# A change to a kernel

A Trainium2 kernel in raw Bass. Each change is traced through the code before it is run; then its result is given, and at the end why.

## The inputs

From the reference program:

~~~python
D_MODEL = 1024
BATCH = 1
SEQ = 512
DEPTH = 1
CHUNK = 64
Q_BLOCK = 128
CONV_DIM = D_MODEL // 2
CONV_WIDTH = 3
N_HEADS = 8
NOPE_DIM = 64
ROPE_DIM = 32
V_DIM = 64
Q_LORA = 384
KV_LORA = 256
ROPE_THETA = 10000.0
D_FF = 2816
PLE_DIM = 256
EPS = 1e-6
QK_DIM = NOPE_DIM + ROPE_DIM
SPLIT_SIZES = (CONV_DIM, CONV_DIM, CONV_DIM, Q_LORA, KV_LORA, ROPE_DIM, D_MODEL, D_MODEL)
N_IN = CONV_DIM * 3 + Q_LORA + KV_LORA + ROPE_DIM + 2 * D_MODEL
DEPTH_2 = 2
N_MIXERS = 3
EXPAND = 2
D_INNER = EXPAND * D_MODEL
GLA_HEADS = 4
GLA_DK = D_MODEL // GLA_HEADS
GLA_DV = D_INNER // GLA_HEADS
GLA_RANK = 16
GLA_GATE_NORM = 16.0
GLA_CHUNK = 64
DSA_HEADS = 16
DSA_HEAD_DIM = D_INNER // DSA_HEADS
IDX_HEADS = 8
IDX_DIM = 64
TOPK_MAX = 256
ATTN_SCALE = DSA_HEAD_DIM ** -0.5
INDEX_SCALE = (IDX_HEADS ** -0.5) * (IDX_DIM ** -0.5)
CONV_WIDTH_2 = 31
ROPE_THETA_2 = 500000.0
DSA_ROT_DIM = DSA_HEAD_DIM // 4
IDX_ROT_DIM = IDX_DIM // 4
ALPHA = (2 * DEPTH_2) ** 0.25
NORM_EPS = 1e-5
def setup_inputs(seed=0):
    out = dict(first_inputs(seed))
    for name, value in second_inputs(seed + 1).items():
        if name != "x":
            out[name + "_2"] = value
    return out
def setup_inputs(seed=0):
    import zlib
    import numpy as np
    out = dict(_drawn_inputs(seed))
    spreads = {}
    factors = {'g_q_lat': 8.0,
     'g_kv_lat': 7.359,
     'b_ffn_conv': 7.149,
     'gla_b_a_2': 7.194,
     'gla_gn_g_2': 8.0}
    for name, (base, spread) in spreads.items():
        noise = np.random.default_rng([zlib.crc32(name.encode()), seed]).standard_normal(out[name].shape)
        drawn = base * np.exp(spread * noise) if base else spread * noise
        out[name] = __import__('jax').numpy.asarray(drawn.astype(out[name].dtype))
    for name, factor in factors.items():
        out[name] = (out[name] * factor).astype(out[name].dtype)
    return out
~~~

## The kernel

This version passes the check below. Parts that the changes do not touch are left out, as marked.

~~~python
import numpy as np
from contextlib import ExitStack
import concourse.bass as bass
from concourse import mybir
F32 = mybir.dt.float32
F32R = mybir.dt.float32r
I32 = mybir.dt.int32
U32 = mybir.dt.uint32
ACT = mybir.ActivationFunctionType
ALU = mybir.AluOpType
P = 128
T = 512
QT = T // P
D = 1024
KD = D // P
# ... lines 16 to 27 left out
GH, GDK, GDV, GRANK = 4, 256, 512, 16
# ... lines 29 to 45 left out
U0 = {}
_n = 0
for _name, _count in STAGES:
    U0[_name] = _n
# ... lines 50 to 52 left out
RAW = 4
SLOTS = 2
# ... lines 55 to 85 left out
def index_groups():
    parts = ((0, 3), (3, 6), (6, KD))
# ... lines 88 to 125 left out
class Steps:
    def __init__(self, sem, names, n=1):
        self.sem, self.names, self.n = sem, names, n
# ... lines 129 to 132 left out
    def at(self, name, i=0):
        return i * self.per + (self.credit + self.names.index(name) + 1)
    def done(self, ins, name):
        assert self.names[self.next] == name, (self.names[self.next], name)
        self.next = (self.next + 1) % self.per
        ins.then_inc(self.sem, 1)
GLA_BANK = [(4, 0), (5, 0), (6, 0), (5, T - P)]
GLA_PIECES = (0, 1, 3, 2)
GLA_PACK = [sum(T - P * m for m in range(j)) for j in range(QT)]
GLA_AT = sum(T - P * m for m in range(QT))
GLA_SET = T + GLA_AT
def build(nc, ins, out):
    ctx = ExitStack()
    with ctx:
        def sb(name, shape, dt):
            return ctx.enter_context(nc.sbuf_tensor(name, shape, dt))
        def sem(name):
            return ctx.enter_context(nc.semaphore(name))
        raw = sb("raw", [P, RAW, 8 * P], F32)
        w_hi = sb("w_hi", [P, SLOTS, 8, P], F32R)
        w_lo = sb("w_lo", [P, SLOTS, 8, P], F32R)
        op_hi = sb("op_hi", [P, KD, T], F32R)
        op_lo = sb("op_lo", [P, KD, T], F32R)
# ... lines 156 to 160 left out
        r2 = sb("r2", [P, 32 * T], F32R)
# ... lines 162 to 167 left out
        ps = [ctx.enter_context(nc.psum_tensor(f"bank{b}", [P, T], F32)) for b in range(8)]
# ... lines 169 to 175 left out
        def pair(at, n, x=r2):
# ... lines 177 to 185 left out
        av = r2[:, 24 * T:32 * T].rearrange("p (k n c) -> p k n c", k=QT, n=NH)
        av_parts = r2[:, 24 * T:32 * T].rearrange("p (k a c n) -> p k a c n", k=QT, a=NH // 2, c=4)
        av_hi, av_lo = av_parts[:, :, :, 0:4:3], av_parts[:, :, :, 1:3]
        def by_head(x):
            return x.rearrange("p (a b n) -> p a b n", b=2, n=VD)
        ya_hi, ya_lo = pair(8, 4)
        mix_hi, mix_lo = pair(16, 8)
        f_hi, f_lo = pair(0, HJ)
# ... lines 194 to 199 stand in the diff
        ga_hi, ga_lo = pair(22, 5)
        x2_hi, x2_lo = pair(0, 8)
        def oz_hi(n):
            return op_hi[:, n] if n < KD else x2_hi[:, n - KD]
        def oz_lo(n):
            return op_lo[:, n] if n < KD else x2_lo[:, n - KD]
# ... lines 206 to 209 left out
        ki_hi, ki_lo = op_hi[:, 4], op_lo[:, 4]
        def qi_both(x):
            return (op_lo if x % 2 else op_hi)[:, x // 2]
        half_rows = (slice(0, ID), slice(ID, 2 * ID))
# ... lines 214 to 235 left out
        krows = (slice(64, 128), slice(0, 64))
        rrows = (slice(0, 32), slice(64, 96))
        orows = (slice(0, 64), slice(64, 128))
# ... lines 239 to 249 left out
        key_hi, key_lo = ga_hi[:, 0:2], ga_lo[:, 0:2]
        query_hi, query_lo = [x[:, 2:5].rearrange("p k t -> p (k t)")[:, 0:GLA_AT] for x in (ga_hi, ga_lo)]
# ... lines 252 to 260 left out
        landed = [sem(f"landed{r}") for r in range(RAW)]
        hi_ready = sem("hi_ready")
        half_hi, half_ready = sem("half_hi"), sem("half_ready")
        split_ready = sem("split_ready")
        unit_done = sem("unit_done")
        gain_in, p_in, pos_in = sem("gain_in"), sem("p_in"), sem("pos_in")
        x_in = [sem(f"x_in{n}") for n in range(KD // 2)]
        x_first = sem("x_first")
        cst_in, out_sem = sem("cst_in"), sem("out_sem")
# ... lines 270 to 275 stand in the diff
        def stage(name, n, act, dve, pe):
            S[name] = {"act": Steps(sem(f"act_{name}"), act, n), "dve": Steps(sem(f"dve_{name}"), dve, n),
                       "pe": Steps(sem(f"pe_{name}"), pe, n)}
        M8 = range(KD)
        stage("start", 1,
              [f"{a}{m}" for m in M8 for a in ("hi", "sq")] + ["sqrt", "sin", "abs"],
              [f"{a}{m}" for m in M8 for a in ("lo", "acc") if (a, m) != ("acc", 0)]
# ... lines 283 to 301 left out
        stage("res1", 1, ["e0", "sqrt", "e1", "hi0", "e2", "e3", "hi1"]
# ... lines 303 to 307 left out
        for half in (0, 1):
# ... lines 309 to 315 left out
            else:
                stage("down1", 1, [f"sq{m}" for m in M8],
                      ["f0", "f1", "v1"] + [f"{a}{m}" for m in range(2, KD - 2) for a in "fv"] + [f"f{KD - 2}", f"v{KD - 2}", f"f{KD - 1}", f"v{KD - 1}"], [])
        def res_pairs(first, later):
            return [x for m in range(0, KD, 2) for x in [f"{a}{m + n}" for n in range(2) for a in first] + [f"{later}{m}", f"{later}{m + 1}"]]
        stage("res2", 1, ["e4", "sqrt", "e5", "hi0", "e6", "e7", "hi1", "k0", "k1"] + res_pairs(["hi"], "k")[4:],
              ["rs"] + res_pairs(["sc", "h"], "lo"), ["e4", "sum", "e5", "root", "e6"])
        stage("ple1", 1, ["g0", "g1", "sq0", "g2", "sq1", "g3", "sq2", "sq3"] + [f"{a}{m}" for m in range(4, KD) for a in ("g", "sq")],
# ... lines 324 to 333 stand in the diff
            return gla_names(p, *[f"x{b}k{j}" for j in range(QT)], *[f"x{b}q{j}" for j in range(QT)])
        def gla_scan_dve(b, p):
            return gla_names(p, f"sgl{b}", f"ne{b}", f"po{b}")
        def gla_queries_dve(b, p):
            return gla_names(p, *[f"m{b}q{j}" for j in range(1, QT)], f"l{b}q")
# ... lines 339 to 346 left out
        for p in range(GH):
# ... lines 348 to 364 left out
            elif inner:
# ... lines 366 to 370 left out
            OUT, Y = [f"o{b}" for b in GLA_BLOCKS], [f"y{m}" for m in M8 if m % 2 == 0]
# ... lines 372 to 374 left out
            elif inner:
# ... lines 376 to 379 left out
        def ln_stage(name):
            stage(name, 1, ["ph0", "ph1", "s2n"] + [f"sq{m}" for m in range(5)] + ["sq5", "e0", "sq6", "e1", "sq7", "e2", "e3", "e4", "sqrt", "e5", "hi0", "e6", "hi1", "e7",
# ... lines 382 to 385 left out
                  + [x for m in M8 for x in [f"lo{m}"] + ([f"a{m + 2}", f"b{m + 2}"] if m < KD - 2 else [])],
                  ["y0", "y2", "row", "part", "y4", "y6", "e0", "e1", "total", "e2", "e4", "squares", "e5", "mean", "root", "e6"])
        def ple_stage(name, t):
# ... lines 389 to 394 left out
            else:
                stage(name, 1, [f"g{m}" for m in M8], [f"{a}{m}" for m in M8 for a in ("e", "h")], [])
# ... lines 397 to 404 left out
        for g, (n, first, end, tiles) in enumerate(index_groups()):
# ... lines 406 to 424 left out
        ORDER = ["start", "lat", "attn", "mix", "wo", "res1", "up0", "rope", "down0", "up1", "down1", "res2",
                 "ple1", "res3", "gla_a", "gla", "ln1", "ple2", "idx", "dsa", "ln2", "ple3"]
# ... lines 427 to 442 left out
        def enter(eng, who, name, others=("act", "dve", "pe"), after=None):
# ... lines 444 to 448 left out
            eng.sem_inc(mine.sem, mine.credit)
# ... lines 450 to 455 left out
        def _(sp):
            def load(u, r):
                sp.dma_start(raw[:, r, :], ins["weights"][bass.ds(u, 1)].rearrange("a p n -> (a p) n")).then_inc(landed[r], 16)
            def load_attn(name, r):
                if name[0] == "c":
                    load_from(U0["attn"] + int(name[1:]) + NH, r)
                    return
                if name[0] == "h":
                    u = U0["attn"] + int(name[1:])
                    sp.dma_start(raw[:, r, 0:3 * P], ins["weights"][u, :, 0:3 * P]).then_inc(landed[r], 16)
                    if int(name[1:]) % 2 == 0:
                        for b in range(2):
                            o = VD * (1 - b)
                            head = ins["weights"][u + b, :, 3 * P:5 * P].rearrange("p (k n) -> p k n", k=2)
                            keys = raw[:, r, 3 * P:5 * P].rearrange("p (k n) -> p k n", k=2)
                            sp.dma_start(keys[:, :, o:o + VD], head[:, :, o:o + VD]).then_inc(keys_in, 16)
                    return
                heads = ins["weights"][U0["attn"]:U0["attn"] + NH].rearrange("(a b) p n -> p b a n", b=2)
                for b in range(2):
                    o = (3 + int(name[1])) * P + b * VD
                    sp.dma_start(raw[:, r, 0:T].rearrange("p (a b n) -> p b a n", b=2, n=VD)[:, b], heads[:, b, :, o:o + VD]).then_inc(v_in[int(name[1])], 16)
            def load_dsa(u, name, r):
                n = int(name[1:].partition("c")[0])
                u0 = U0["dsa"] - 1
                if name[0] == "z":
                    load_from(u0 + n, r)
                elif name[0] == "p":
                    load_from(u0 + n + (DH if n < DH // 2 + 2 else DH + KD), r)
                else:
                    c = int(name[3:])
                    first = u0 + 2 * n + (DH + DH // 2 + 2 if c < 2 else 2 * DH + KD)
                    o = c % 2 * 4 * P
                    sp.dma_start(raw[:, r, :].rearrange("p (a n) -> p a n", a=2),
# ... lines 489 to 494 stand in the diff
                sp.dma_start(blocks[:, :, ID:ID + IH], ins["weights"][weights].rearrange("p (k n) -> p k n", n=P)[:, :, 0:IH]).then_inc(wi_in, 16)
                sp.wait_ge(wi_in, 16)
                sp.dma_start(blocks[:, :, 0:ID], ins["weights"][keys].rearrange("p (k n) -> p k n", n=P)[:, :, 0:ID]).then_inc(landed[r], 16)
            n = LOADS
            load_from(0, 0)
            sp.dma_start(h[:, 0], ins["x"][0]).then_inc(x_first, 16)
            sp.dma_start(gain[:, :], ins["gains"]).then_inc(gain_in, 16)
            sp.dma_start(h[:, 1], ins["x"][1]).then_inc(x_in[0], 16)
            load_from(1, 1)
            for k in range(1, KD // 2):
                sp.dma_start(h[:, 2 * k:2 * k + 2], ins["x"][2 * k:2 * k + 2].rearrange("k p t -> p k t")).then_inc(x_in[k], 16)
            sp.dma_start(cst[:, :], ins["consts"]).then_inc(cst_in, 16)
            for u in range(2, RAW):
                load_from(u, u)
            for i, name in enumerate(("positions", "positions_2")):
                sp.dma_start(rope_cos[:, i].bitcast(I32), ins[name].broadcast_to([P, T])).then_inc(pos_in, 16)
            def load_gla(name, r):
# ... lines 512 to 515 left out
                load_from(U0["gla"] - 2 + 16 * p + at, r)
# ... lines 517 to 519 left out
            rounds = keys_unit // RAW
            gla_first, gla_rounds = U0["gla"] // RAW, U0["ln1"] // RAW
            for u in range(RAW, first * RAW):
                sp.wait_ge(split_ready, u - RAW + 1)
                if u < U0["attn"]:
                    load_from(u, u % RAW)
                elif u < U0["mix"]:
                    load_attn(ATTN_UNITS[u - U0["attn"]], u % RAW)
                elif u < U0["mix"] + 6:
                    load_from(U0["mix"] - 2 + first_columns[u - U0["mix"]], u % RAW)
                else:
                    load_from(u - 2, u % RAW)
            def load_rounds(first, rounds, ahead=2):
                with sp.Fori(first, rounds) as k:
                    for r in range(RAW):
                        sp.wait_ge(split_ready, k * RAW + (r - RAW + 1))
                        load(k * RAW + (r - ahead), r)
# ... lines 537 to 543 stand in the diff
            load_round(U0["res2"] // RAW)
            low_round = gla_low_unit // RAW
            load_rounds(U0["res2"] // RAW + 1, low_round)
            for k in range(low_round, gla_first):
                load_round(k)
            for u in range(gla_first * RAW, gla_rounds * RAW):
                sp.wait_ge(split_ready, u - RAW + 1)
                load_gla(GLA_UNITS[u - U0["gla"]], u % RAW)
            load_rounds(gla_rounds, rounds)
            for u in range(rounds * RAW, n):
                sp.wait_ge(split_ready, u - RAW + 1)
                if u == keys_unit:
                    load_index_keys(u % RAW)
                elif U0["dsa"] <= u < U0["ln2"]:
                    load_dsa(u, DSA_UNITS[u - U0["dsa"]], u % RAW)
                else:
                    load_from(u - (1 if u >= U0["ln2"] else 2), u % RAW)
            end = S[ORDER[-1]]
            for m in M8:
                sp.wait_ge(end["dve"].sem, end["dve"].at(f"h{m}"))
                sp.dma_start(out[m], h[:, m]).then_inc(out_sem, 16)
            for who in ("act", "dve", "pe"):
                sp.wait_ge(end[who].sem, end[who].total)
            sp.wait_ge(out_sem, 16 * KD)
        @block.gpsimd
        def _(pool):
# ... lines 570 to 572 left out
            def missing(u):
                return sum(x % RAW == u % RAW and u > x for x in values)
            convs = [attn_unit(f"c{n}") for n in range(3 * JC)]
            def split_half(u, r):
                s, n = r % SLOTS, sorted(convs).index(u) + 1
                pool.wait_ge(unit_done, u - (SLOTS - 1))
                hi, lo = [w[:, s].rearrange("p k n -> p (k n)")[:, 0:4 * P] for w in (w_hi, w_lo)]
                pool.sem_inc(pool_held, 1)
# ... lines 581 to 597 stand in the diff
                    pool.wait_ge(v_in[values.index(u)], 32)
                    split(u, r, True, T)
                else:
                    pool.wait_ge(landed[r], 16 * (u // RAW + 1 - missing(u)))
                    if u in convs:
                        split_half(u, r)
# ... lines 604 to 613 stand in the diff
        @block.tensor
        def _(pe):
            def split_mm(o, ah, al, bh, bl, start, stop, skip=False):
                pe.matmul(o, ah, bh, start=start, stop=False, skip_group_check=skip)
                pe.matmul(o, ah, bl, start=False, stop=False, skip_group_check=skip)
                return pe.matmul(o, al, bh, start=False, stop=stop, skip_group_check=skip)
            def blocks(o, s, kbs, xh, xl, stop=True, start=True):
                for n, (kb, k) in enumerate(kbs):
                    mm = split_mm(o, w_hi[:, s, kb], w_lo[:, s, kb], xh[:, k], xl[:, k],
                                  start and n == 0, stop and n == len(kbs) - 1)
                return mm
            def unit(u, parity, bank, xh=op_hi, xl=op_lo):
                pe.wait_ge(split_ready, u + 1)
                blocks(ps[bank][:, :], parity, [(k, k) for k in range(8)], xh, xl).then_inc(unit_done, 1)
# ... lines 628 to 635 left out
            def column_sum(bank, x, first, last):
                for t in range(QT):
                    mm = pe.matmul(ps[bank][:, t:t + 1], x[:, t * P:(t + 1) * P], ones[:, 0:1], start=first and t == 0, stop=last,
                                   skip_group_check=True)
# ... lines 640 to 644 left out
            def blockwise(u0, before, units=range(4)):
                d = S[before]["dve"]
                for c in units:
                    pe.wait_ge(split_ready, u0 + c + 1)
                    for kk in range(2):
                        k = 2 * c + kk
                        pe.wait_ge(d.sem, d.at(f"lo{k}"))
                        for m in range(4):
                            mm = split_mm(ps[m][:, :], w_hi[:, (u0 + c) % 2, 4 * kk + m], w_lo[:, (u0 + c) % 2, 4 * kk + m],
                                          op_hi[:, k], op_lo[:, k], k == 0, k == KD - 1)
# ... lines 655 to 663 left out
            pe.wait_ge(split_ready, u + 5)
            blocks(ps[5][:, :], 0, [(k, k) for k in range(6)], op_hi, op_lo, stop=False)
            pe.wait_ge(d.sem, d.at("acc2"))
            z.done(row_sum(4, 0, acc), "sum_q")
            blocks(ps[5][:, :], 0, [(k, k) for k in range(6, KD)], op_hi, op_lo, start=False).then_inc(unit_done, 1)
            pe.wait_ge(d.sem, d.at("rs_q"))
            z.done(row(ps[7], ln_column(3)), "root_q")
            pe.wait_ge(split_ready, u + 6)
            blocks(ps[6][:, :], 1, [(k, k) for k in range(4)], op_hi, op_lo, stop=False)
            pe.wait_ge(d.sem, d.at("acc4"))
            z.done(row_sum(4, 0, fx[:, 9, :]), "sum_kv")
            blocks(ps[6][:, :], 1, [(k, k) for k in range(4, 6)], op_hi, op_lo, start=False, stop=False)
            pe.wait_ge(d.sem, d.at("rs_kv"))
            z.done(row(ps[4], ln_column(4)), "root_kv")
            blocks(ps[6][:, :], 1, [(k, k) for k in range(6, KD)], op_hi, op_lo, start=False).then_inc(unit_done, 1)
            lat_d = d
            a, d, z = enter(pe, "pe", "attn", ())
            def conv_unit(n, first, end):
# ... lines 682 to 689 left out
                if first == 4:
                    pe.wait_ge(split_ready, u + 1)
# ... lines 692 to 699 left out
            def mix_gate(n, first, end):
                u = U0["mix"] + n
                if first == 0:
                    pe.wait_ge(split_ready, u + 1)
# ... lines 704 to 710 left out
            def mla_query(n):
# ... lines 712 to 714 left out
                pe.wait_ge(split_ready, u + 1)
# ... lines 716 to 724 left out
            def mla_keys(n):
# ... lines 726 to 728 left out
                blocks(ps[0][:, :], attn_unit(f"h{n}") % 2, [(3 + k, k) for k in range(2)], kvn_hi, kvn_lo).then_inc(unit_done, 1)
# ... lines 730 to 765 left out
            for k in range(2):
                u = attn_unit(f"V{k}")
                pe.wait_ge(split_ready, u + 1)
# ... lines 769 to 814 left out
            def mix_out(u, s, m):
                pe.wait_ge(split_ready, u + 1)
                blocks(ps[4 * m + 2][:, :], s, [(k, k) for k in range(4)], ya_hi, ya_lo)
                blocks(ps[4 * m + 3][:, :], s, [(4 + k, k) for k in range(4)], ob_hi, ob_lo).then_inc(unit_done, 1)
# ... lines 819 to 842 left out
            pe.wait_ge(split_ready, u + 1)
            blocks(ps[0][:, :], u % 2, early, mix_hi, mix_lo, stop=False)
            pe.wait_ge(split_ready, u + 2)
            blocks(ps[1][:, :], (u + 1) % 2, early[:4], mix_hi, mix_lo, stop=False)
            pe.wait_ge(mix_d.sem, mix_d.at("lob", mix_last))
            blocks(ps[0][:, :], u % 2, late, mix_hi, mix_lo, start=False).then_inc(unit_done, 1)
            blocks(ps[1][:, :], (u + 1) % 2, early[4:] + late, mix_hi, mix_lo, start=False).then_inc(unit_done, 1)
            for m in range(2, KD):
                u = U0["wo"] + m
                pe.wait_ge(split_ready, u + 1)
# ... lines 853 to 866 left out
            pe.wait_ge(split_ready, U0["res1"] + 1)
# ... lines 868 to 880 left out
            for c in range(4):
                s = (u + c) % 2
                pe.wait_ge(split_ready, u + c + 1)
# ... lines 884 to 897 left out
            pe.wait_ge(split_ready, u + 1)
            pe.wait_ge(a.sem, a.at(f"sq{KD - 2}"))
            blocks(ps[4][:, :], u % 2, [(k, k) for k in range(3)], op_hi, op_lo, stop=False)
            for n, x in enumerate((acc, fx[:, 11, :])):
# ... lines 902 to 905 left out
                for t in range(QT):
                    mm = pe.matmul(ps[5][:, t:t + 1], x[:, t * P:(t + 1) * P], ones[:, 0:1], start=n == 0 and t == 0, stop=n == 1,
                                   skip_group_check=True)
            z.done(mm, "sum2")
            blocks(ps[4][:, :], u % 2, [(k, k) for k in range(3, 6)], op_hi, op_lo, stop=False, start=False)
            pe.wait_ge(d.sem, d.at("rs2"))
            z.done(row(ps[6], ln_column(3)), "row2")
            blocks(ps[4][:, :], u % 2, [(k, k) for k in range(6, KD)], op_hi, op_lo, start=False).then_inc(unit_done, 1)
            res1_a = a
            for half in (0, 1):
# ... lines 916 to 918 left out
                if half:
                    for n in range(2):
                        unit(u + n, (u + n) % 2, 4 + n)
                    with pe.Fori(0, (HJ - 1) // 2) as i:
# ... lines 923 to 941 left out
                pe.wait_ge(up_d.sem, up_d.at("lo", HJ - 2))
                a, d, z = enter(pe, "pe", name, ())
                if half == 0:
                    with pe.Fori(0, 2) as i:
                        for m2 in range(2):
# ... lines 947 to 949 left out
                            for v in range(3):
                                c = 3 * m2 + v
                                pe.wait_ge(split_ready, i * 6 + (U0[name] + c + 1))
                                for kb in range(8):
# ... lines 954 to 958 left out
                                        pe.wait_ge(up_d.sem, up_d.at("lo", HJ - 1))
                                    s = (U0[name] + c) % 2
                                    mm = split_mm(ps[2 * m2 + m][:, :], w_hi[:, s, kb], w_lo[:, s, kb],
# ... lines 962 to 965 left out
                else:
                    for g in range(KD // 2):
# ... lines 968 to 970 left out
                        for v in range(3):
                            u = U0[name] + 3 * g + v
                            pe.wait_ge(split_ready, u + 1)
                            for kb in range(min(8, 2 * HJ - 8 * v)):
                                m, k = divmod(8 * v + kb, HJ)
                                if g == 0 and m == 0 and k == HJ - 1:
                                    pe.wait_ge(up_d.sem, up_d.at("lo", HJ - 1))
# ... lines 978 to 988 stand in the diff
                            if k == 0 and m >= 2 and embedded:
                                pe.wait_ge(a.sem, a.at(f"e{4 + m}"))
                            pe.matmul(ps[m][:, :], w_hi[:, s, 4 * kk + m], op_hi[:, k], start=k == 0, stop=False)
                            pe.matmul(ps[m][:, :], w_lo[:, s, 4 * kk + m], op_hi[:, k], start=False, stop=False)
# ... lines 993 to 999 stand in the diff
            rope_d = S["rope"]["dve"]
            pe.wait_ge(rope_d.sem, rope_d.at("pl1"))
            pe.wait_ge(down_d.sem, down_d.at(f"f{KD - 2}"))
            ple_part("res2", 4, 2, p_hi, p_lo)
            pe.wait_ge(down_d.sem, down_d.at(f"f{KD - 1}"))
            ple_part("res2", 5, 3, p_hi, p_lo, (0,))
            pe.wait_ge(down_d.sem, down_d.at(f"v{KD - 1}"))
            z.done(row_sum(5, 0, acc), "sum")
            ple_part("res2", 5, 3, p_hi, p_lo, (1,))
            pe.wait_ge(d.sem, d.at("rs"))
            z.done(row(ps[6], ln_column(4)), "root")
            for m in (2, 3):
                pe.wait_ge(a.sem, a.at(f"e{m + 2}"))
                ple_part("res2", m + 4, m, p_hi, p_lo)
            enter(pe, "pe", "ple1", ())
            res_blockwise(U0["ple1"], a, d, True)
# ... lines 1016 to 1023 left out
            pe.wait_ge(ple_a.sem, ple_a.at(f"sq{KD - 1}"))
            z.done(column_sum(4, fx[:, 11, :], False, True), "sum")
            pe.wait_ge(d.sem, d.at("rs"))
            z.done(row(ps[5], ln_column(4)), "root")
            res3_a, res3_d = a, d
# ... lines 1029 to 1044 stand in the diff
                    mm.then_inc(unit_done, 1)
            gla_d = d
            a, d, z = enter(pe, "pe", "gla", ())
            def gla_gate(b, p):
                if p == 0:
                    pe.wait_ge(gla_d.sem, gla_d.at(f"mn{4 + (3, 0, 1, 2).index(b)}"))
                    bank = 4 + (b + 2) % 4
                else:
# ... lines 1053 to 1055 left out
                    elif b < 3:
# ... lines 1057 to 1061 left out
            def gla_values(c, p):
                u = gla_unit(f"v{c}_{p}")
                pe.wait_ge(split_ready, u + 1)
                for t in range(QT):
                    if c == 0:
                        if p:
                            pe.wait_ge(a.sem, a.at(f"{('k0', 'q1', 'k1', 'q0')[t]}c_{p}"))
                        else:
                            pe.wait_ge(gla_d.sem, gla_d.at(QK[t]))
# ... lines 1071 to 1074 left out
                    for kk in range(2):
                        k = 2 * c + kk
                        wh = w_hi[:, u % 2, 4 * kk:4 * kk + 4].rearrange("p k n -> p (k n)")
                        wl = w_lo[:, u % 2, 4 * kk:4 * kk + 4].rearrange("p k n -> p (k n)")
                        mm = split_mm(ps[t][:, :], op_hi[:, k, t * P:(t + 1) * P], op_lo[:, k, t * P:(t + 1) * P],
                                      wh, wl, k == 0, k == KD - 1)
                mm.then_inc(unit_done, 1)
            def gla_query_key(x, p):
# ... lines 1083 to 1085 left out
                elif p == 1:
                    pe.wait_ge(d.sem, d.at(f"vl{b}_0"))
                elif b < 3:
# ... lines 1089 to 1091 left out
            def gla_products(b, p):
# ... lines 1093 to 1098 left out
                for j in range(QT):
                    t, o = slice(j * P, (j + 1) * P), GLA_PACK[j]
                    later = slice(o, o + T - j * P)
                    mm = split_mm(gla_product(j), key_hi[:, b, t], key_lo[:, b, t], query_hi[:, later], query_lo[:, later],
                                  b == 0 and GLA_BANK[j][1] == 0, b == 1, skip=True)
                z.done(mm, f"A{b}_{p}")
            def gla_out(p):
# ... lines 1106 to 1108 left out
                for b in GLA_BLOCKS:
                    if p == 0 and 4 + b == q0_bank(1):
                        pe.wait_ge(a.sem, a.at("q0c_1"))
                    for j in range(QT):
                        if b == GLA_BLOCKS[0]:
                            pe.wait_ge(d.sem, d.at(f"atl{j}_{p}"))
                        later = slice(GLA_PACK[j], GLA_PACK[j] + T - j * P)
                        mm = split_mm(ps[4 + b][:, j * P:T], gv_hi[:, j, b * P:(b + 1) * P], gv_lo[:, j, b * P:(b + 1) * P],
                                      weight_hi[:, later], weight_lo[:, later], j == 0, j == QT - 1)
# ... lines 1118 to 1122 left out
            def gla_project(p, first=0, end=KD):
# ... lines 1124 to 1127 left out
                for m in range(first, end):
# ... lines 1129 to 1131 left out
                    if m % 2 == 0:
                        pe.wait_ge(split_ready, u + 1)
# ... lines 1134 to 1160 left out
            def ln_rows(name):
                a, d, z = S[name]["act"], S[name]["dve"], S[name]["pe"]
                def project(m):
                    c = m // 4
                    if m % 4 == 0:
                        pe.wait_ge(split_ready, U0[name] + c + 1)
# ... lines 1167 to 1193 left out
            def ln_blockwise(u0, name):
                a, d = S[name]["act"], S[name]["dve"]
                for c in range(4):
                    s = (u0 + c) % 2
                    pe.wait_ge(split_ready, u0 + c + 1)
# ... lines 1199 to 1269 left out
            def index_part(n, first, end):
                if first == 0:
                    pe.wait_ge(split_ready, u + n + 1)
# ... lines 1273 to 1286 left out
            pe.wait_ge(split_ready, u + 7)
            blocks(ps[2][:, :], (u + 6) % 2, [(k, k) for k in range(KD)], x2_hi, x2_lo).then_inc(unit_done, 1)
            def index_gate(n, first, end):
                if first == 0:
                    pe.wait_ge(split_ready, dsa_unit(f"z{n}") + 1)
# ... lines 1292 to 1321 left out
            def dsa_projection(n, first, end):
                if first == 0:
                    pe.wait_ge(split_ready, dsa_unit(f"p{n}") + 1)
# ... lines 1325 to 1366 left out
            def dsa_out(pair, c, first=0, end=8):
                u = dsa_unit(f"P{pair}c{c}")
                if first == 0:
                    pe.wait_ge(split_ready, u + 1)
# ... lines 1371 to 1441 left out
        def _(act):
# ... lines 1443 to 1767 left out
            act.wait_ge(unit_done, gla_low_unit + 1)
            for n in range(2):
                hi(a, f"ah{n}", ga_hi[32 * n:32 * n + 32, 0], ps[4][0:32, :])
            for m in M8:
                if m < KD - 1:
                    act.wait_ge(z.sem, z.at(f"a{m}"))
                else:
                    act.wait_ge(unit_done, U0["gla_a"] + 6)
# ... lines 1776 to 2078 left out
        def _(dve):
# ... lines 2080 to 2089 left out
            def at(tile, i):
                return tile[:, bass.ds(i, 1), :].rearrange("p a t -> p (a t)")
# ... lines 2092 to 2101 left out
            def rotate(steps, step, n, i, f, tmp, table, rows, half):
                size = 2 * half
                swap = [(r + half) % size + (r - r % size) if r % 32 < size else r for r in range(32)]
                if step == "sw":
                    dve.sem_inc(dve_held, 1)
# ... lines 2107 to 2224 left out
            def mla_key_low(n):
# ... lines 2226 to 2228 left out
                rows = krows[n % 2]
                lo(d, f"kl_{n}", ak_lo[rows, n % 2], ps[0][rows, :], ak_hi[rows, n % 2])
            def mla_mask(q, n):
# ... lines 2232 to 2234 left out
                dve.sem_inc(dve_held, 1)
# ... lines 2236 to 2247 left out
            def mla_out_low(n):
                sync(a, f"oh_{n}")
                rows, other = orows[n % 2], orows[1 - n % 2]
# ... lines 2251 to 2391 left out
            for half in (0, 1):
# ... lines 2393 to 2419 left out
                if half == 0:
# ... lines 2421 to 2432 left out
                    for step, part in enumerate(TURN):
                        for n in range(2):
                            sync(d, f"red{step}{n}" if step else f"whole{n}")
                            stt(d, f"red{step + 1}{n}", later_angle(n), later_turns(n), -part, later_angle(n), ALU.mult, ALU.add)
# ... lines 2437 to 2439 left out
                    for n in range(2):
                        sync(a, f"abs{n}")
                        d.done(dve.tensor_scalar(later_turns(n), later_turns(n), -1.0, np.pi / 2, ALU.mult, ALU.add), f"quarter{n}")
                    for n in range(2):
                        sync(a, f"sin{n}")
                        d.done(dve.tensor_scalar(rope_sin[:, 1 + n, :], rope_sin[:, 1 + n, :], const("sign")[:, 1 + n:2 + n], None, ALU.mult), f"sin{n}")
# ... lines 2446 to 2463 left out
            def res_sum(m, f, g, spread, tile, kept):
                if m >= 2:
                    sync(a, f"{kept}{m - 2}")
                stt(d, f"sc{m}", tile(m), f[:, m], gcol(g, m), spread, ALU.mult, ALU.mult)
                sync(d, f"sc{m}")
                add(d, f"h{m}", tile(m), tile(m), h[:, m])
            def res_low(m, tile):
                sync(a, f"hi{m}")
                lo(d, f"lo{m}", op_lo[:, m], tile(m), op_hi[:, m])
            a, d, z = enter(dve, "dve", "res2", ())
# ... lines 2474 to 2507 left out
                res_sum(m + 1, ebuf, "g_ple_post", ps[5][:, :], last_tile, "t")
                res_low(m, last_tile)
                res_low(m + 1, last_tile)
            a, d, z = enter(dve, "dve", "gla_a")
# ... lines 2512 to 2523 stand in the diff
            for c, n in enumerate(QK):
                d.done(dve.tensor_scalar(h[:, c], ps[c][:, :], GDK ** -0.5 if c < 2 else 1.0, None, ALU.mult), n)
            gate_a, gate_d = a, d
            gsq = sweep((2, 0))
            a, d, z = enter(dve, "dve", "gla", ())
            def gla_log_gate(m):
                sync(gate_a, f"ln{m}")
                sync(gate_d, f"mn{m}")
                d.done(dve.tensor_tensor(ebuf[:, m], gate_low(m), ebuf[:, m], ALU.subtract), f"g{m}_0")
            def gla_scans(b, p):
# ... lines 2534 to 2539 left out
                d.done(dve.tensor_tensor_scan(gl, const("ones"), g, 0.0, ALU.mult, ALU.add), f"sgl{b}_{p}")
                sync(d, f"sgl{b}_{p}")
                middles = gl.rearrange("p (j t) -> p j t", t=P)[:, :, CHUNK - 1]
                d.done(dve.tensor_scalar(st[:, 8 * b:8 * b + 4], middles, -1.0 / GATE_NORM, None, ALU.mult), f"ne{b}_{p}")
                d.done(dve.tensor_scalar(st[:, 8 * b + 4:8 * b + 8], middles, 1.0 / GATE_NORM, None, ALU.mult), f"po{b}_{p}")
# ... lines 2545 to 2556 left out
            def gla_queries(b, p, blocks):
# ... lines 2558 to 2561 left out
                for j in blocks:
                    later = gla_query(b)[:, GLA_PACK[j]:GLA_PACK[j] + T - j * P]
                    sync(a, f"x{b}q{j}_{p}")
                    mul(d, f"m{b}q{j}_{p}", later, h[:, b, j * P:T], later)
# ... lines 2566 to 2573 left out
            def gla_weights(p):
                sync(z, f"A1_{p}")
                dve.sem_inc(dve_held, 1)
                for j in GLA_PIECES:
                    d.done(dve.copy_predicated(gla_product(j)[:, 0:P], later_keys.bitcast(U32), const("causal")[:, 0:P]), f"cp{j}_{p}")
                for j in GLA_PIECES:
                    later = slice(GLA_PACK[j], GLA_PACK[j] + T - j * P)
                    sync(a, f"ath{3 if j == 1 else j}_{p}")
                    lo(d, f"atl{j}_{p}", weight_lo[:, later], gla_product(j), weight_hi[:, later])
# ... lines 2583 to 2588 left out
            def gla_gated(b, p):
                sync(a, f"z{b}_{p}")
                sync(a, f"osq{b}_{p}")
                stt(d, f"on{b}_{p}", gla_tile(b), h[:, 4 + b], gcol("gla_gn_g_2", p * 4 + b), ps[4 + b][:, :], ALU.mult, ALU.mult)
# ... lines 2593 to 2801 left out
            def index_rotate(b, rows, table, half):
# ... lines 2803 to 2809 left out
                dve.sem_inc(dve_held, 1)
# ... lines 2811 to 2882 left out
            def dsa_mask(q, n):
                sync(z, f"s{q}_{n}")
                bias = fx[:, 3 + q, 0:P * (q + 1)] if q else const("causal")[:, T - P:T]
                dve.sem_inc(dve_held, 1)
# ... lines 2887 to 2945 left out
def weight_units(a):
# ... lines 2947 to 2949 left out
        at = 0
# ... lines 2951 to 2959 left out
        for at, c, n in pieces:
# ... lines 2961 to 3000 left out
        first = half * HJ
# ... lines 3002 to 3022 left out
    for n in range(GH):
# ... lines 3024 to 3031 left out
        rows = a["gla_w_out_2"][0][n * GDV:(n + 1) * GDV]
# ... lines 3033 to 3049 left out
    for half, heads in enumerate((range(DH // 2 + 2), range(DH // 2 + 2, DH))):
        for n in heads:
            put(col(w, n * P))
        rows = a["dsa_w_out_2"][0][half * D:(half + 1) * D]
# ... lines 3054 to 3088 left out
def arrays_of(a):
    def columns(x):
# ... lines 3091 to 3097 left out
def kernel(**inputs):
# ... lines 3099 to 3102 left out
    ins = {n: nc.dram_tensor(f"in_{n}", x.shape, mybir.dt.from_np(x.dtype), kind="ExternalInput").ap() for n, x in arrays.items()}
# ... lines 3104 to 3107 left out
~~~

## The check

Each version is built for the chip and then run in the instruction-level simulator with its race detector on. The run must end, and the outputs must be finite and agree with the reference within bounds. A version can fail by a data race, a semaphore race, a deadlock, NaN or inf, wrong values, a read of memory that it has not written, or a refusal by the build. The simulator fills memory that was never written with NaN and refuses most reads of bytes that still belong to an earlier tile.

## Change 1, to the kernel above

~~~diff
--- before.py
+++ after.py
@@ -194,6 +194,8 @@
         p_hi, p_lo = pair(24, 2)
         p_early_hi, p_early_lo = pair(0, 2)
         p_raw = [rope_cos[:, 0, :], rope_sin[:, 0, :]]
+        rank_up = r2[:, 8 * T:10 * T]
+        rank_down = r2[:, 10 * T:11 * T].rearrange("p (k n) -> p k n", n=64)
         go_hi, go_lo = pair(0, 4)
         gv_hi, gv_lo = pair(8, 4)
         at_hi, at_lo = pair(16, 3)
@@ -270,6 +272,7 @@
         v_in = [sem(f"v_in{k}") for k in range(2)]
         wi_in = sem("wi_in")
         keys_in = sem("keys_in")
+        rank_in = sem("rank_in")
         pool_held, dve_held = sem("pool_held"), sem("dve_held")
         cleared = sem("cleared")
         S = {}
@@ -324,10 +327,9 @@
               ["e0", "e1", "e2", "v1", "e3", "v2", "v3"] + [f"{a}{m}" for m in range(4, KD - 1) for a in "ev"] + [f"e{KD - 1}"], [])
         stage("res3", 1, ["sqrt"] + res_pairs(["hi"], "t"), ["rs"] + res_pairs(["sc", "h"], "lo"), ["sum", "root"])
         QK = ["q0", "q1", "k0", "k1"]
-        rank_rows = 96
-        gla_low_unit, gla_up_unit = U0["gla_a"] + 3, U0["gla_a"] + 5
+        gla_low_unit, gla_up_unit = U0["gla_a"] + 3, U0["gla_a"] + 4
         stage("gla_a", 1, ["ah0", "ah1"] + [f"ab{m}" for m in M8] + ["ex0", "ex1", "ln0", "ln1"] + [f"{a}{m}" for a in ("ex", "ln") for m in range(2, KD)],
-              ["later", "al", "w_lo", "w_hi"] + [f"mn{m}" for m in M8] + QK, [f"a{m}" for m in range(KD - 1)])
+              ["later", "sm", "al"] + [f"mn{m}" for m in M8] + QK, [f"a{m}" for m in range(KD - 1)])
         def gla_names(p, *names):
             return [f"{x}_{p}" for x in names if 0 <= p < GH]
         def gla_decays_act(b, p):
@@ -489,6 +491,10 @@
                                  ins["weights"][first:first + 2, :, o:o + 4 * P].rearrange("a p n -> p a n")).then_inc(landed[r], 16)
             def load_from(u, r):
                 sp.dma_start(raw[:, r, :], ins["weights"][u]).then_inc(landed[r], 16)
+            def load_rank(u, r):
+                sp.dma_start(raw[0:32, r, :], ins["weights"][u, 0:32]).then_inc(landed[r], 16)
+                for g in range(1, QT):
+                    sp.dma_start(raw[32 * g:32 * g + 32, r, :], ins["weights"][u, 0:32]).then_inc(rank_in, 16)
             def load_index_keys(r):
                 keys, weights = U0["idx"] + 2, U0["idx"] + 5
                 blocks = raw[:, r, :].rearrange("p (k n) -> p k n", n=P)
@@ -537,7 +543,11 @@
             def load_round(k):
                 for u in range(k * RAW, (k + 1) * RAW):
                     sp.wait_ge(split_ready, u - RAW + 1)
-                    load_from(U0["res1"] - 1 if u == U0["res2"] else u - 1 if u in (*range(U0["up0"], U0["res2"]), gla_low_unit) else u - 3 if u == gla_low_unit + 1 else u - 2, u % RAW)
+                    if u == gla_up_unit:
+                        load_rank(u - 1, u % RAW)
+                    else:
+                        load_from(U0["res1"] - 1 if u == U0["res2"] else u - 1 if u in (*range(U0["up0"], U0["res2"]), gla_low_unit)
+                                  else u - 4 if u == gla_up_unit + 1 else u - 2, u % RAW)
             load_rounds(first, U0["up0"] // RAW)
             load_round(U0["up0"] // RAW)
             load_rounds(U0["up0"] // RAW + 1, U0["res2"] // RAW, 1)
@@ -581,17 +591,33 @@
                 pool.tensor_scalar(hi, raw[:, r, 0:4 * P], 1.0, 0.0, ALU.mult, ALU.add).then_inc(half_hi, 1)
                 pool.wait_ge(half_hi, n)
                 pool.tensor_tensor(lo, raw[:, r, 0:4 * P], hi.bitcast(F32), ALU.subtract).then_inc(half_ready, 1)
-            def split(u, r, free, w=8 * P, at=0):
+            def split(u, r, free, w=8 * P, at=0, done=None):
                 s = r % SLOTS
                 if free:
-                    pool.wait_ge(unit_done, u - (SLOTS - 1))
+                    pool.wait_ge(unit_done, done or u - (SLOTS - 1))
                 hi = w_hi[:, s].rearrange("p k n -> p (k n)")[:, at:w]
                 lo = w_lo[:, s].rearrange("p k n -> p (k n)")[:, at:w]
                 pool.sem_inc(pool_held, 1)
                 pool.tensor_scalar(hi, raw[:, r, at:w], 1.0, 0.0, ALU.mult, ALU.add).then_inc(hi_ready, 1)
                 pool.wait_ge(hi_ready, u + 1)
                 pool.tensor_tensor(lo, raw[:, r, at:w], hi.bitcast(F32), ALU.subtract).then_inc(split_ready, 1)
+            def split_rank_down(u, r):
+                x = raw[:, r, :].rearrange("p (k n) -> p k n", n=P)[:, :, 0:32]
+                hi, lo = rank_down[:, :, 0:32], rank_down[:, :, 32:64]
+                pool.sem_inc(pool_held, 1)
+                pool.tensor_scalar(hi, x, 1.0, 0.0, ALU.mult, ALU.add).then_inc(hi_ready, 1)
+                pool.wait_ge(hi_ready, u + 1)
+                pool.tensor_tensor(lo, x, hi.bitcast(F32), ALU.subtract).then_inc(split_ready, 1)
+            def split_rank_up(u, r):
+                pool.wait_ge(rank_in, 16 * (QT - 1))
+                pool.sem_inc(pool_held, 1)
+                pool.tensor_scalar(rank_up, raw[:, r, :], 1.0, 0.0, ALU.mult, ALU.add).then_inc(hi_ready, 1)
+                pool.wait_ge(hi_ready, u + 1)
+                rows = slice(32, 64)
+                pool.tensor_tensor(rank_up[rows], raw[rows, r, :], rank_up[rows].bitcast(F32), ALU.subtract).then_inc(split_ready, 1)
+                pool.wait_ge(split_ready, u + 1)
             first, rounds = -(-U0["mix"] // RAW), LOADS // RAW
+            rank_round = gla_low_unit // RAW
             for u in range(first * RAW):
                 r = u % RAW
                 if u in values:
@@ -604,10 +630,23 @@
                     if u in pairs:
                         pool.wait_ge(keys_in, 32 * (pairs.index(u) + 1))
                     split(u, r, u >= SLOTS, 5 * P if u in pairs else 3 * P if u in queries else 8 * P, 4 * P if u in convs else 0)
-            with pool.Fori(first, rounds) as k:
-                for r in range(RAW):
-                    pool.wait_ge(landed[r], k * 16 + (16 - 16 * missing(first * RAW + r)))
-                    split(k * RAW + r, r, True)
+            def split_rounds(some):
+                with pool.Fori(*some) as k:
+                    for r in range(RAW):
+                        pool.wait_ge(landed[r], k * 16 + (16 - 16 * missing(first * RAW + r)))
+                        split(k * RAW + r, r, True)
+            split_rounds((first, rank_round))
+            for u in range(rank_round * RAW, (rank_round + 2) * RAW):
+                pool.wait_ge(landed[u % RAW], 16 * (u // RAW + 1 - missing(u)))
+                if u == gla_low_unit:
+                    split_rank_down(u, u % RAW)
+                elif u == gla_up_unit:
+                    split_rank_up(u, u % RAW)
+                elif u in (gla_up_unit + 1, gla_up_unit + 2):
+                    split(u, u % RAW, True, done=u - 3)
+                else:
+                    split(u, u % RAW, True)
+            split_rounds((rank_round + 2, rounds))
             for u in range(rounds * RAW, LOADS):
                 pool.wait_ge(landed[u % RAW], 16 * (u // RAW + 1 - missing(u)))
                 split(u, u % RAW, True)
@@ -978,11 +1017,11 @@
                                 mm = split_mm(ps[(2 * g + m) % 4][:, :], w_hi[:, u % 2, kb], w_lo[:, u % 2, kb],
                                               f_hi[:, k], f_lo[:, k], k == 0, k == HJ - 1)
                             mm.then_inc(unit_done, 1)
-            def res_blockwise(u, a, d, embedded, columns=range(4)):
+            def res_blockwise(u, a, d, embedded, columns=range(4), parts=range(2)):
                 for c in columns:
                     s = (u + c) % 2
                     pe.wait_ge(split_ready, u + c + 1)
-                    for kk in range(2):
+                    for kk in parts:
                         k = 2 * c + kk
                         pe.wait_ge(a.sem, a.at(f"hi{k}"))
                         for m in range(4):
@@ -993,7 +1032,8 @@
                         pe.wait_ge(d.sem, d.at(f"lo{k}"))
                         for m in range(4):
                             mm = pe.matmul(ps[m][:, :], w_hi[:, s, 4 * kk + m], op_lo[:, k], start=False, stop=k == KD - 1)
-                    mm.then_inc(unit_done, 1)
+                    if kk:
+                        mm.then_inc(unit_done, 1)
             down_d = d
             a, d, z = enter(pe, "pe", "res2", ())
             pe.wait_ge(split_ready, U0["res2"] + 1)
@@ -1029,16 +1069,22 @@
             a, d, z = enter(pe, "pe", "gla_a", ())
             u = U0["gla_a"]
             res_blockwise(u, res3_a, res3_d, False, range(3))
-            pe.wait_ge(split_ready, u + 4)
-            blocks(ps[4][:, :], (u + 3) % 2, [(k, k) for k in range(KD - 2)], op_hi, op_lo, stop=False)
-            pe.wait_ge(res3_d.sem, res3_d.at(f"lo{KD - 1}"))
-            blocks(ps[4][:, :], (u + 3) % 2, [(k, k) for k in range(KD - 2, KD)], op_hi, op_lo, start=False).then_inc(unit_done, 1)
-            res_blockwise(u + 1, res3_a, res3_d, False, range(3, 4))
-            pe.wait_ge(d.sem, d.at("w_hi"))
+            pe.wait_ge(split_ready, gla_low_unit + 1)
+            for k in M8:
+                if k == KD - 1:
+                    pe.wait_ge(res3_d.sem, res3_d.at(f"lo{k}"))
+                pe.matmul(ps[4][0:64, :], rank_down[:, k], op_hi[:, k], start=k == 0, stop=False, skip_group_check=True)
+                mm = pe.matmul(ps[4][0:32, :], rank_down[:, k, 0:32], op_lo[:, k], start=False, stop=k == KD - 1, skip_group_check=True)
+            mm.then_inc(unit_done, 1)
+            res_blockwise(u + 2, res3_a, res3_d, False, range(3, 4), range(1))
+            pe.wait_ge(res3_a.sem, res3_a.at(f"t{KD - 1}"))
+            pe.wait_ge(d.sem, d.at("al"))
             for m in range(KD):
+                if m == 4:
+                    res_blockwise(u + 2, res3_a, res3_d, False, range(3, 4), range(1, 2))
                 if m >= 4:
                     pe.wait_ge(d.sem, d.at(f"mn{m - 4}"))
-                mm = pe.matmul(ps[4 + (m + 1) % 4][:, :], w_hi[0:rank_rows, (u + 5) % 2, m], ga_hi[0:rank_rows, 0], start=True, stop=True)
+                mm = pe.matmul(ps[4 + (m + 1) % 4][:, :], rank_up[:, m * P:(m + 1) * P], ga_hi[:, 0], start=True, stop=True)
                 if m < KD - 1:
                     z.done(mm, f"a{m}")
                 else:
@@ -2512,12 +2558,10 @@
             def gate_low(m):
                 return h[:, 2 + m] if 2 <= m < 6 else fx[:, 5 + m if m < 2 else m - 6, :]
             d.done(dve.tensor_tensor_scan(later_keys, ones, ident, 1.0, ALU.mult, ALU.subtract), "later")
+            dve.wait_ge(unit_done, gla_low_unit + 1)
+            d.done(dve.tensor_copy(ga_hi[96:128, 0], ps[4][32:64, :]), "sm")
             sync(a, "ah1")
             lo(d, "al", ga_hi[64:96, 0], ps[4][0:32, :], ga_hi[0:32, 0])
-            dve.wait_ge(split_ready, gla_up_unit + 1)
-            s = gla_up_unit % SLOTS
-            d.done(dve.tensor_copy(w_hi[32:64, s], w_lo[0:32, s]), "w_lo")
-            d.done(dve.tensor_copy(w_hi[64:96, s], w_hi[0:32, s]), "w_hi")
             for m in M8:
                 sync(a, f"ab{m}")
                 d.done(dve.tensor_scalar(gate_low(m), ps[4 + (m + 1) % 4][:, :], gcol("gla_b_a_2", m), 0.0, ALU.add, ALU.min), f"mn{m}")
~~~

### Trace

1. The diff in order.
   - `rank_up` (r2 8T to 10T) and `rank_down` (r2 10T to 11T, eight blocks of 64) are new views.
   - `rank_in` is a new semaphore.
   - `gla_up_unit` moves from U+5 to U+4, with U = `U0["gla_a"]`. `rank_rows` goes. The DVE steps become `later, sm, al`.
   - `load_rank` and a new branch in `load_round` change which file unit lands where.
   - `split` gains `done`. `split_rank_down` and `split_rank_up` are new, and the Pool loop is cut around two unrolled rounds.
   - `res_blockwise` gains `parts` and increments `unit_done` only after kk = 1.
   - PE `gla_a` is rewritten: `ps[4]` gets 64 or 32 rows, the fourth column is cut in two halves, and the rank-up contraction has 128 rows.
   - DVE drops the two `w_hi` copies and adds `sm`.

2. Unit mapping. Before, U+3 loads file unit U+2, U+4 loads U+1 and U+5 loads U+3. After, U+3 still loads u-1 = U+2. U+4 is the up unit, `load_rank(u - 1)` = U+3. U+5 takes `u - 4` = U+1, the fourth column. On PE, `res_blockwise(u + 2, ..., range(3, 4))` waits `split_ready` U+2+3+1 = U+6 and uses slot (U+5)%2. All agree.

3. `load_rank` counts. One DMA adds 16 to `landed[r]`, as every other unit does, and three add 48 to `rank_in`. Pool waits `16 * (QT - 1)` = 48, the full sum of all three, so all have landed. The raw slot is free: SP waits `split_ready` u-3 first, which is the split of unit u-4 in that slot. Closed.

4. Pool rounds. Rounds `rank_round` and `rank_round + 1` hold eight units. U+3 sits at an offset of at most 3, so U+6 sits at an offset of at most 6 and is inside the unrolled part. The landed thresholds use `u // RAW + 1 - missing(u)`, the formula of the other unrolled loops. Closed.

5. Weight slots. U+3 and U+4 no longer use `w_hi`. U+5 overwrites the slot last used by U+1 and waits `unit_done` U+2, meaning units through U+1 are done. U+6 overwrites the slot of U+2 and waits U+3. U+7 waits U+6, which PE reaches only with the last rank-up matmul, after the column half that read the slot of U+5. Is there a cycle? The split of U+5 needs U+2, which the first three columns give, so PE's wait for U+6 splits is met. Closed.

6. Who else holds r2 8T to 11T? `f_hi, f_lo = pair(0, HJ)` covers it, read by PE in `down1`. Before `split_rank_down`, Pool has passed the `unit_done` wait of the split of U+2 (U+1), so PE is past `down1`. Afterwards `gv_hi` (pair(8, 4)) overwrites it. The values come from PE matmuls issued after the last rank-up matmul, and the Trainium skill's TensorE page has matmuls complete in program order, so a consumer of those products follows the rank reads. The gv writer's wait is in left-out lines.

7. `split_rank_up`. The full `tensor_scalar` writes 128 rows, `hi_ready` is awaited, then rows 32 to 64 become raw minus hi in place. Element for element the input and output addresses agree. Rows are then hi, lo, hi, hi. PE reads after `split_ready` U+6, above the U+5 that this unit gives. Closed.

8. Rank algebra. `rank_down[:, k]` has hi in columns 0 to 31 and lo in 32 to 63, so `ps[4][0:64]` gets hi·x_hi above and lo·x_hi below; the second matmul adds hi·x_lo to rows 0 to 31. The first one at k = 0 has `start=True` over quadrants 0 and 1; everything later accumulates with the bits set. `sm` copies rows 32 to 63 to `ga_hi[96:128, 0]`, multiplied by a hi block. The four products are right.

9. `sm` against Act. Act reads `ps[4][0:32]` for `ah0` and `ah1` while DVE reads `ps[4][32:64]`. By the Trainium skill's PSUM page, different quadrants of one bank may be accessed together. `al` follows `sync(a, "ah1")`. PE rewrites bank 4 at m = 3 after `al`, by which time Act and DVE have read it. Closed.

10. The `unit_done` order: rank-down gives U+4, the second half of the column gives U+5, the last rank-up gives U+6. Act waits `gla_low_unit + 1` = U+4 for `ah` and U+6 for the last `ab`. DVE's q/k copies come after `ab7`, so the fourth column is finished. Closed.

11. Operand readiness in the rank-down loop. `res_blockwise(u, ..., range(3))` runs c = 0, 1, 2, so k = 2c + kk reaches 5; it waits `hi0` to `hi5` and `lo0` to `lo5`. The old code used `range(KD - 2)`, k = 0 to 5, then waited for `lo{KD - 1}` and only then ran k = 6 and 7. The new loop is `for k in M8:` with `if k == KD - 1: pe.wait_ge(..., res3_d.at(f"lo{k}"))`. At k = 0 to 5 the operands are covered. At k = 7 they are covered by `lo7`. At k = 6, `op_hi[:, 6]` and `op_lo[:, 6]` are read with no wait in the loop. Does something else cover them?

12. Candidates for that order.
    - `lo5` on DVE: `res_pairs(["sc", "h"], "lo")` gives sc4 h4 sc5 h5 lo4 lo5 sc6 h6 sc7 h7 lo6 lo7. `lo5` precedes everything of tile 6.
    - `hi5` on Act: the steps are hi4 hi5 t4 t5 hi6 hi7 t6 t7, and hi6 itself needs h6, later than `lo5`.
    - `split_ready` U+4: Pool waits on `landed`, `hi_ready` and `unit_done`. `unit_done` comes from PE, and `landed` from SP loads held by `split_ready`. Neither passes through the `res3` step semaphores of Act or DVE.
    - `enter(pe, "pe", "gla_a", ())` names no other engines.
    - The waits for `t7`, for `al` and for hi6 and lo6 in `res_blockwise(u + 2, ...)` are all issued after this loop.
    So Act's write of `op_hi[:, 6]` (`hi6`) and DVE's write of `op_lo[:, 6]` (`lo6`) are unordered with PE's reads. The wait one tile later cannot order reads already issued.

13. Effect. PE can reach k = 6 right after k = 5 while DVE is still doing sc6, h6, sc7, h7, lo6. The old contents of tile 6 are finite from an earlier stage, so no NaN is forced. The lack of an edge does not depend on timing, so a race detector sees it on any schedule.

14. Weighing. Loads, slots, counters, rank algebra and bank 4 close. The missing order at k = 6 is certain and comes before any comparison of values. Stale tile 6 would also bend the gate values, but that is met later. The forecast is a data race on `op_hi[:, 6]` and `op_lo[:, 6]` between PE and Act/DVE in `gla_a`.

Verdict before the run: it fails with a data race (chance of passing: 5 in 100).

### Result

The version failed with a data race.

~~~text
RaceCondition: Single-core race (core 0)
READ(op_hi) without proper synchronization with prior op WRITE(op_hi) which is Activation instruction #417, but this READ is only synchronized with Activation instructions through #414.
Prior Instruction I-10247 : ACT Activation wait:S[dve_res3]>=46 out=[dt.float32r@op_hi_set+3072:[[4096, 128], [1, 512]]] in=[dt.float32@bank6_set:[[512, 128], [1, 512]], 0, 1, 0] func=ActivationFunctionType.Copy  update:S[act_res3]++1
Current Instruction I-4303 :  PE Matmult out=[dt.float32@bank4_set:[[512, 64], [1, 512]]] in=[dt.float32r@op_hi_set+3072:[[4096, 128], [1, 512]], dt.float32r@r2_set+5504:[[16384, 128], [1, 64]]] start_tensor_calc=False stop_tensor_calc=False tile_size=(128, 64) tile_position=(0, 0) 
~~~

## Trying a fix

Steps 11 and 12 found it. `op_hi_set+3072` is tile 6 (6 × 512), and `r2_set+5504` is `rank_down[:, 6]` (10 × 512 + 6 × 64). Act #417 is `hi6`; #414 is `hi5`, three steps earlier. PE needs `lo6`, which follows `hi6`, before k = 6.

~~~diff
--- before.py
+++ after.py
@@ -1072,5 +1072,5 @@
             pe.wait_ge(split_ready, gla_low_unit + 1)
             for k in M8:
-                if k == KD - 1:
+                if k >= KD - 2:
                     pe.wait_ge(res3_d.sem, res3_d.at(f"lo{k}"))
                 pe.matmul(ps[4][0:64, :], rank_down[:, k], op_hi[:, k], start=k == 0, stop=False, skip_group_check=True)
~~~

At k = 6 PE now waits for `lo6`. `res_low` syncs on `hi6` before `lo6`, so one wait orders both halves of the tile; k = 7 keeps `lo7`. Neither step depends on this loop, so no cycle appears, and no count changes. What remains is a fault hidden so far: the unequal row counts in `ps[4]`, the left-out users of the new `r2` ranges, or the `gv_hi` writer. The trace closed most of these. Chance of passing: 85 in 100.

The patched version passed the check.

The run confirms that with `lo6` awaited at k = 6 the check passes, and that none of the remaining doubts the forecast listed fails in it; the patched version was not run on a chip. The try's remark that the trace closed most of those doubts says too much: of the three named, only the row counts in `ps[4]` were argued through, in step 8, while the other users of the `r2` ranges and the `gv_hi` writer's wait stand partly or wholly in left-out lines. The patch cures the fault: PE's reads of tile 6 now follow both writes. It keeps the whole change and gives up only the unordered start of k = 6. The printed code shows no second place to mend, since `res_blockwise` waits for its own `hi` and `lo` steps.

## Why change 1 failed

The rule is the message's own: a read must be ordered after the write that fills its operand. The Trainium skill's architecture page says engines run in parallel and synchronize only through semaphores, so a chip could multiply stale tile 6 and give wrong gates. Before the change, the wait for `lo7` stood ahead of the second `blocks` call and so protected k = 6 as well as k = 7.

The trace in hindsight. The forecast was right, and steps 11 and 12 decided it. The message shows the gap on `op_hi`; that `op_lo[:, 6]` was open too follows from the code. One remark in step 3 overstates: not every other unit adds 16 to `landed[r]`, since the `V` units add only to `v_in`, which `missing(u)` likely allows for; the forecast does not rest on it. Step 12 is too broad where it says that neither `unit_done` nor `landed` passes through the `res3` step semaphores: the split of U+2 waits for `unit_done` U+1, which PE gives only after its waits for `hi0`, `lo0`, `hi1` and `lo1`. So `split_ready` U+4 does follow those early steps, but it reaches nothing of tile 6, and the step's conclusion holds. Step 6 rests on left-out lines for the layout of `pair` and the `gv` writer; step 13's finite old contents also rest on writes partly left out. The pass of the patched version settles for the simulator the doubts on loads, weight slots, bank 4, `rank_up` and `r2` reuse; it settles none of them for the chip.

To carry over. When a split loop with one wait between its parts is merged into a single loop with a conditional wait, list the wait that covers each index, including those that the old wait covered merely by standing before them.
